# A change to a kernel

A Trainium2 kernel in raw Bass. Each change is traced through the code before it is run; then its result is given, and at the end why.

## The inputs

From the reference program:

~~~python
D_MODEL = 1024
BATCH = 1
SEQ = 1024
DEPTH = 1
N_MLSTM_HEADS = 4
MLSTM_WIDTH = D_MODEL // 2
V_HEAD_DIM = MLSTM_WIDTH // N_MLSTM_HEADS
QK_HEAD_DIM = V_HEAD_DIM // 2
QK_WIDTH = N_MLSTM_HEADS * QK_HEAD_DIM
N_GATES = 4 * N_MLSTM_HEADS
CHUNK = 128
N_FOURIER_GROUPS = 4
FOURIER_WIDTH = D_MODEL - MLSTM_WIDTH
FOURIER_GROUP_DIM = FOURIER_WIDTH // N_FOURIER_GROUPS
MIX_WIDTH = MLSTM_WIDTH + FOURIER_WIDTH
IN_SPLITS = [QK_WIDTH, QK_WIDTH, MLSTM_WIDTH, MLSTM_WIDTH, FOURIER_WIDTH, N_GATES]
IN_COLS = sum(IN_SPLITS)
D_FF = 4 * D_MODEL
N_MOD = 6
ALPHA = (2 * DEPTH) ** 0.25
BETA = (8 * DEPTH) ** -0.25
LN_EPS = 1e-5
_first_inputs = first_inputs
_narrow_inputs = first_inputs
DEPTH_2 = 2
N_HEADS = 8
QK_NOPE = 128
QK_ROPE = 64
V_HEAD = 128
Q_LORA = 384
KV_LORA = 256
ATTN_WIDTH = N_HEADS * V_HEAD
ROPE_THETA = 10000.0
Q_BLOCK = 128
CONV_WIDTH = D_MODEL
CONV_K = 31
RMS_EPS = 1e-6
N_MIXERS = 2
N_MLA = (DEPTH_2 + 1) // 2
N_CONV = DEPTH_2 // 2
HEAD_DIM = 64
def setup_inputs(seed=0):
    out = dict(first_inputs(seed))
    for name, value in second_inputs(seed + 1).items():
        if name != "x":
            out[name + "_2"] = value
    for name, value in third_inputs(seed + 2).items():
        if name != "x":
            out[name + "_3"] = value
    return out
def setup_inputs(seed=0):
    import zlib
    import numpy as np
    out = dict(_drawn_inputs(seed))
    spreads = {}
    factors = {}
    for name, (base, spread) in spreads.items():
        noise = np.random.default_rng([zlib.crc32(name.encode()), seed]).standard_normal(out[name].shape)
        drawn = base * np.exp(spread * noise) if base else spread * noise
        out[name] = __import__('jax').numpy.asarray(drawn.astype(out[name].dtype))
    for name, factor in factors.items():
        out[name] = (out[name] * factor).astype(out[name].dtype)
    return out
~~~

## The kernel

This version passes the check below. Parts that the changes do not touch are left out, as marked.

~~~python
from contextlib import ExitStack
import concourse.bass as bass
from concourse import mybir
F32 = mybir.dt.float32
I32 = mybir.dt.int32
ALU = mybir.AluOpType
ACT = mybir.ActivationFunctionType
AX = mybir.AxisListType
P = 128
SEQ = 1024
D = 1024
NT = SEQ // P
DT = D // P
# ... lines 14 to 18 left out
class Steps:
    def __init__(self, sem, names, rounds=1, base=0):
        self.sem, self.names, self.rounds, self.turn, self.base = sem, names.split(), rounds, 0, base
    def did(self, name):
        assert self.names[self.turn % len(self.names)] == name, (name, self.names, self.turn)
        self.turn += 1
        return self.sem, 1
    def after(self, i, name):
        return self.sem, self.base + i * len(self.names) + (self.names.index(name) + 1)
    def lead(self):
        return self.sem, len(self.names)
    def all(self, lead=0):
        return self.sem, self.base + (self.rounds + lead) * len(self.names)
FF_GROUPS = 4
# ... lines 33 to 59 left out
def build(nc, io, out):
    with ExitStack() as ctx:
        def sb(name, shape, dt=F32):
            return ctx.enter_context(nc.sbuf_tensor(name, shape, dt))
        def sem(name):
            return ctx.enter_context(nc.semaphore(name))
        X = sb("X", [P, DT, SEQ])
        H = sb("H", [P, DT, SEQ])
        ABC = sb("ABC", [P, 3 * DT, SEQ])
        A, B, C = ABC[:, 0:DT, :], ABC[:, DT:2 * DT, :], ABC[:, 2 * DT:3 * DT, :]
        Af, Bf, Cf, Hf = (t[:, :, :].rearrange("p m t -> p (m t)") for t in (A, B, C, H))
# ... lines 71 to 78 left out
        mod = sb("mod", [P, 48])
# ... lines 80 to 86 left out
        weights_landed = [sem(f"weights_landed{s}") for s in range(RING)]
        products_done = sem("products_done")
        banks_free = sem("banks_free")
        params_landed = sem("params_landed")
        x_landed = [sem(f"x_landed{m}") for m in range(DT)]
        ones_ready = sem("ones_ready")
        out_written = [sem(f"out_written{n}") for n in range(2)]
        def steps(tag, names, rounds=1):
            return Steps(sem(tag), names, rounds)
        def order(first, last):
            for p in range(first, last, 2):
                for h in range(2):
                    for m in (p, p + 1):
                        yield m, h
# ... lines 101 to 116 left out
        def linear(pe, name, rhs, first=0, last=None, ready=None, between=None):
            t0, n, chunks = START[name]
            for m, h in order(first, n if last is None else last):
                s = t0 + m
                if h == 0:
                    landed(pe, s, s)
                pe.wait_ge(banks_free, EV_LEAD + count(name, m, h) - 4)
                for k in range(chunks):
                    if between and (m, h, k) in between:
                        between[m, h, k]()
                    if ready and m == first:
                        pe.wait_ge(*ready(k, h))
                    mm = nc.tensor.matmul(bank[:, 2 * (m % 2) + h, :], ring[:, s % RING, k * P:(k + 1) * P],
                                          rhs(k)[:, h * HALF:(h + 1) * HALF],
                                          start=(k == 0), stop=(k == chunks - 1), skip_group_check=bool(between))
                mm.then_inc(products_done, 1)
        def take(eng, name, op, first=0, last=None, between=None):
            for m, h in order(first, START[name][1] if last is None else last):
                eng.wait_ge(products_done, MM_LEAD + count(name, m, h))
                op(bank[:, 2 * (m % 2) + h, :], m, h).then_inc(banks_free, 1)
                if between:
                    between(m, h)
        def taken(name, m=None):
            t0, n, _ = START[name]
            return banks_free, 2 * (t0 + (n if m is None else m)) + EV_LEAD
        def took(name, m, h):
            return banks_free, EV_LEAD + count(name, m, h)
        def half_of(t, m, h):
            return t[:, m, h * HALF:(h + 1) * HALF]
# ... lines 146 to 148 left out
        def norm_steps(slot, kind, names):
            if (slot, kind) not in norm_kinds:
                norm_kinds[slot, kind] = [sem(f"norm{slot}_{kind}"), 0]
            shared = norm_kinds[slot, kind]
            made = Steps(shared[0], names, 1, shared[1])
            shared[1] += len(made.names)
            return made
        class Norm:
            def __init__(self, tag, slot, banks=(4, 6), n=DT, centred=False, affine=False, rows=False, total=False, twin=None, pairs=None, outside=False, bare=False):
                self.slot, self.banks, self.n, self.centred, self.affine = slot, banks, n, centred, affine
# ... lines 159 to 164 stand in the diff
                    self.stat = norm_steps(slot, "stat", "0 1")
                    self.std = norm_steps(slot, "std", "msq0 mean0 0 msq1 mean1 1" if centred else "0 1")
                    self.small = norm_steps(slot, "small", " ".join((f"var{j} floor{j} " if centred else "") + f"rstd{j}" for j in range(2)))
                else:
                    if not outside:
                        self.squared = norm_steps(slot, "squared", " ".join(f"{m}_{h}" for m, h in pairs))
                        kinds = ("s", "q") if centred and not total else ("q",)
                        self.summed = norm_steps(slot, "summed", " ".join(f"{w}{m}_{h}" for m, h in pairs for w in kinds if m))
                    self.stat = norm_steps(slot, "stat", "0 1")
                    names = "moved{0} msq{0} var{0} floor{0} rstd{0}" if centred else "rstd{0}"
                    names = "moved{0} once{0} twice{0} rstd{0} both{0}" if twin else names
                    self.small = norm_steps(slot, "small", " ".join(names.format(j) for j in range(2)))
                    self.std = norm_steps(slot, "std", "0 1")
                    self.spread = norm_steps(slot, "spread", "0 1")
                if bare:
                    return
                self.out = norm_steps(slot, "out", " ".join((f"c{jk} " if centred else "") + f"o{jk}" for jk in halves))
                if affine:
                    self.done = norm_steps(slot, "affine", " ".join(halves))
            def col(self, what, j):
                return norm_cols[:, self.slot % 2, 16 * j + 4 * what:16 * j + 4 * what + 4]
            def ready(self, k, j):
                return self.done.after(0, f"{j}_{k}") if self.affine else self.out.after(0, f"o{j}_{k}")
            def all(self):
                return self.done.all() if self.affine else self.out.all()
        def norm_square(act, N, m, h, src, ready, scale=1.0):
            act.wait_ge(*ready)
            if m == 0:
                dst = N.sq_sum[:, h, :]
            else:
                dst = bank[:, N.banks[0] + h, :]
                if m > 1:
                    act.wait_ge(*N.summed.after(0, f"q{m - 1}_{h}"))
            nc.scalar.activation(dst, src, ACT.Square, scale=scale).then_inc(*N.squared.did(f"{m}_{h}"))
        def norm_add(v, N, m, h, src=None, src0=None, ready=None):
            if m == 0:
                return
            if src is not None:
                v.wait_ge(*ready)
                if m > 1:
                    v.wait_ge(*N.summed.after(0, f"s{m - 1}_{h}"))
                nc.vector.tensor_tensor(N.sum[:, h, :], src0 if m == 1 else N.sum[:, h, :], src, ALU.add
                                        ).then_inc(*N.summed.did(f"s{m}_{h}"))
            v.wait_ge(*N.squared.after(0, f"{m}_{h}"))
            if m > 1:
                v.wait_ge(*N.summed.after(0, f"q{m - 1}_{h}"))
            nc.vector.tensor_tensor(N.sq_sum[:, h, :], N.sq_sum[:, h, :], bank[:, N.banks[0] + h, :], ALU.add
                                    ).then_inc(*N.summed.did(f"q{m}_{h}"))
        def norm_stat(pe, N, j):
            if N is ln_conv:
                pe.wait_ge(*conv_sums.all())
            else:
                pe.wait_ge(*N.summed.after(0, f"q{N.n - 1}_{j}"))
            for what, sums in enumerate((N.sq_sum, N.sum) if N.centred else (N.sq_sum,)):
# ... lines 219 to 222 left out
        def norm_std(act, N, j, eps):
            if N.centred:
# ... lines 225 to 233 left out
        def norm_rstd(v, N, j):
            if N.centred:
# ... lines 236 to 284 left out
        def chain_square(act, N, j, k, dst, src, ready):
            act.wait_ge(*ready)
# ... lines 287 to 314 left out
        def in_sequence(kind, names, rounds=1):
            if kind not in sequences:
                sequences[kind] = [sem(kind), 0]
            shared = sequences[kind]
            made = Steps(shared[0], names, rounds, shared[1])
            shared[1] += rounds * len(made.names)
            return made
        class Seven:
            def __init__(self, pairs, sums, bank0, vector):
# ... lines 324 to 328 left out
                self.dve = in_sequence("seven_vector", " ".join(f"{what}_{j}" for j in range(n) for what in vector(j).split()))
            def bank(self, j, slot):
                return bank[:, (6 * j + slot + self.bank0) % 8, :]
            def tile(self, j, which):
                name, pair = self.pairs[j]
# ... lines 334 to 340 left out
            def after(self, j, what):
                return self.dve.after(0, f"{what}_{j}")
# ... lines 343 to 360 left out
        def seven_product(S, j, slot, lhs, rhs, start=True):
# ... lines 362 to 365 left out
        def seven_products(pe, S, j, rhs, free, ready={}, beside=None):
            def before(product):
                for wait in ready.get(product, []):
                    pe.wait_ge(*wait)
            b11, b21, b22, t1, t2, t3, t4 = rhs
# ... lines 371 to 385 left out
            seven_product(S, j, 2, s2, t2).then_inc(products_done, 1)
            before("p5")
            seven_product(S, j, 3, s1, t1).then_inc(*S.pe.did("p5"))
            before("p7")
            pe.wait_ge(*S.lhs.after(j, "s3"))
            seven_product(S, j, 4, s3, t3).then_inc(*S.pe.did("p7"))
# ... lines 392 to 395 left out
            seven_product(S, j, 4, S.weights(j, 1, 1), t4, start=False).then_inc(products_done, 1)
        def quarter(t, part, h):
            return t[:, 4 * part:4 * part + 4, h * HALF:(h + 1) * HALF]
# ... lines 399 to 403 left out
        if 1 in BLOCKS:
            c_row = C[:, 7, :]
            c_landed = sem("c_landed")
            ada_landed = [sem(f"ada_landed{n}") for n in range(4)]
            ada_order = [8 * (n % 2 == 0) + n // 2 for n in range(16)] + list(range(16, 48))
            ada_slot = lambda n: B[:, n, :] if n < 8 else A[:, n - 8, :] if 13 <= n < 16 else C[:, 2 + (n - 8) % 5, :]
            ada_act = steps("ada_scalar", "silu")
            ada_dve = steps("ada_vector", " ".join(f"tile{n}" for n in range(48)))
            mod_ready = steps("mod_vector", "first second rest")
            x_total = steps("x_total", "s1 s2 s3")
            ln_in = Norm("ln_in", 0, centred=True, outside=True, bare=True)
            IN_ORDER = [(j, k) for first in (0, 4) for j in range(2) for k in range(first, first + 4)]
            in_squared = steps("in_squared", " ".join(f"s{m}" for m in range(DT)))
            in_summed = steps("in_summed", " ".join(f"q{m}" for m in range(1, DT)))
            in_rstd = steps("in_rstd", "0 1")
            in_centred, in_scaled, in_ready = (steps(f"in_{what}", " ".join(f"{j}_{k}" for j, k in IN_ORDER))
                                               for what in ("centred", "scaled", "ready"))
# ... lines 421 to 427 stand in the diff
            gate_products = steps("gate_products", "both")
            folds = steps("folds", " ".join(f"even{g} odd{g}" for g in range(4)))
            channel_dft = steps("channel_dft", "low0 low1 high0 high1 low2 high2 low3 high3 middle")
            channel_taken_v = steps("channel_taken_vector", "low0 low1 high0 high1 middle")
            channel_taken_a = steps("channel_taken_scalar", "low2 high2 low3 high3")
# ... lines 433 to 437 left out
            lstm_landed = sem("lstm_landed")
# ... lines 439 to 457 left out
            x_again = sem("x_again")
            seven_proj = Seven([("proj", p) for p in range(1, 8)], [sums_in(X[:, 6:8, :]), sums_in(B[:, 6:8, :])], 6,
                               lambda j: "c11 v w c22 c12 c21")
            rhs_proj = in_sequence("seven_operands", "t3 t2 t4 t1")
            t3_proj, t2_proj, t4_proj = (fours(X[:, n:n + 2, :]) for n in (0, 2, 4))
            out_gates = steps("out_gates", "g0 g1 g2 g3")
# ... lines 464 to 477 stand in the diff
            chan_dft = kept[:, 0:2 * P]
            spectra = Hf[:, 0:4 * SEQ].rearrange("p (s g n) -> p s g n", s=4, g=4)
            folded = norm_sums.rearrange("p w j t -> p (w j) t")
            folded_in = [kept[:, 2 * P + g * HALF:2 * P + (g + 1) * HALF] if g < 2 else folded[:, g, :] for g in range(4)]
            middle = small[:, 0:4]
# ... lines 483 to 523 left out
        def chain_tensor(pe, name, N1, N2):
            def sums(j, *tiles_):
                for k in tiles_:
                    chain_sum(pe, N2, j, k, half_of(C, k, j), half_of(X, k, j))
            pe.wait_ge(*taken(name))
            sums(0, 0, 1, 2)
            norm_stat(pe, N1, 1)
            sums(0, 3, 4)
            norm_spread(pe, N1, 1)
            sums(0, 5, 6, 7)
            sums(1, *range(DT))
        def chain_scalar(act, name, N1, N2, eps1, eps2, gain, bias, summed, gain2=None, bias2=None):
            def affine(j, *tiles_):
                for k in tiles_:
                    norm_affine(act, N1, j, k, half_of(X, k, j), gain(k), bias(k))
                    chain_square(act, N2, j, k, half_of(C, k, j), half_of(X, k, j), N1.done.after(0, f"{j}_{k}"))
            def affine2(j, *tiles_):
# ... lines 541 to 547 stand in the diff
                if (m, h) == (7, 0):
                    norm_std(act, N1, 0, eps1)
            affine(0, 2, 3, 4)
            norm_std(act, N1, 1, eps1)
            affine(0, 5, 6, 7)
            affine(1, 0, 1, 2, 3)
            chain_std(act, N2, 0, eps2)
            affine(1, 4, 5, 6, 7)
            affine2(0, 0, 1, 2, 3)
            chain_std(act, N2, 1, eps2)
            affine2(0, 4, 5, 6, 7)
            affine2(1, *range(DT))
        def chain_vector(v, name, N1, N2, evict, summed, gain2=None):
            def first(j, *tiles_):
                for k in tiles_:
                    norm_out(v, N1, j, k, half_of(X, k, j), half_of(C, k, j))
            def second(j, *tiles_):
                for k in tiles_:
# ... lines 566 to 575 stand in the diff
            def rest():
                first(0, 2, 3, 4)
                norm_rstd(v, N1, 1)
                first(0, 5, 6, 7)
                first(1, 0, 1, 2, 3)
                chain_rstd(v, N2, 0)
                first(1, 4, 5, 6, 7)
                second(0, 0, 1, 2, 3)
                chain_rstd(v, N2, 1)
                second(0, 4, 5, 6, 7)
                second(1, *range(DT))
            return between, rest
        def b1_sync(sp):
# ... lines 589 to 609 left out
            for name in ["dft", "mix"] + [f"{w}{g}" for g in range(FF_GROUPS) for w in ("up", "down")]:
                stream(sp, name)
        def b1_gpsimd(pool):
# ... lines 613 to 630 left out
            nc.gpsimd.tensor_tensor(t3_proj, quarter(H, 1, 1), quarter(H, 0, 1), ALU.subtract).then_inc(*rhs_proj.did("t3"))
            pool.wait_ge(*rhs_proj.after(0, "t3"))
            nc.gpsimd.tensor_tensor(t2_proj, t3_proj, quarter(H, 0, 0), ALU.add).then_inc(*rhs_proj.did("t2"))
            seven_lhs(pool, S, 0, "s1", "s2")
            pool.wait_ge(*rhs_proj.after(0, "t2"))
            nc.gpsimd.tensor_tensor(t4_proj, quarter(H, 1, 0), t2_proj, ALU.subtract).then_inc(*rhs_proj.did("t4"))
            seven_lhs(pool, S, 0, "s3", "s4")
            pool.wait_ge(*gate_products.all())
            nc.gpsimd.tensor_tensor(quarter(H, 0, 1), quarter(H, 0, 1), quarter(H, 0, 0), ALU.subtract).then_inc(*rhs_proj.did("t1"))
# ... lines 640 to 677 left out
            nc.gpsimd.tensor_tensor(t3_up, quarter(H, 1, 1), quarter(H, 0, 1), ALU.subtract).then_inc(*rhs_up.did("t3"))
            pool.wait_ge(*rhs_up.after(0, "t3"))
            nc.gpsimd.tensor_tensor(t2_up, t3_up, quarter(H, 0, 0), ALU.add).then_inc(*rhs_up.did("t2"))
            seven_lhs(pool, S, 0, "s1", "s2")
            pool.wait_ge(products_done, MM_LEAD + count("up0", 1, 1))
            nc.gpsimd.tensor_tensor(quarter(H, 0, 1), quarter(H, 0, 1), quarter(H, 0, 0), ALU.subtract).then_inc(*rhs_up.did("t1"))
            seven_lhs(pool, S, 0, "s3", "s4")
            pool.wait_ge(*rhs_up.after(0, "t2"))
            nc.gpsimd.tensor_tensor(t4_up, quarter(H, 1, 0), t2_up, ALU.subtract).then_inc(*rhs_up.did("t4"))
            def hidden_sums(g, q):
                low, high = (lambda h: half_of(hid, q, h)), (lambda h: half_of(hid, q + 4, h))
# ... lines 689 to 691 left out
                else:
                    pool.wait_ge(*up_done(g, q, 3))
                nc.gpsimd.tensor_tensor(t3_down[:, q], high(1), low(1), ALU.subtract).then_inc(*rhs_down.did("t3"))
                pool.wait_ge(*rhs_down.after(i, "t3"))
                nc.gpsimd.tensor_tensor(t2_down[:, q], t3_down[:, q], low(0), ALU.add).then_inc(*rhs_down.did("t2"))
                nc.gpsimd.tensor_tensor(low(1), low(1), low(0), ALU.subtract).then_inc(*rhs_down.did("t1"))
                pool.wait_ge(*rhs_down.after(i, "t2"))
                if i:
                    pool.wait_ge(*up_done(g, q, 4))
                nc.gpsimd.tensor_tensor(t4_down[:, q], high(0), t2_down[:, q], ALU.subtract).then_inc(*rhs_down.did("t4"))
# ... lines 702 to 710 stand in the diff
            def token_sums(j, what, rows, first=False):
                for c in range(4):
                    mm = nc.tensor.matmul(bank[:, 4 + j, 4 * what + c:4 * what + c + 1], rows[:, c * P:(c + 1) * P], mean_of[:, 0:1],
                                          start=first and c == 0, stop=True, skip_group_check=True)
                return mm
# ... lines 716 to 744 left out
            proj_rhs = (quarter(H, 0, 0), quarter(H, 1, 0), quarter(H, 1, 1), quarter(H, 0, 1), t2_proj, t3_proj, t4_proj)
            for j in range(7):
                ready = {0: {"p6": [taken("proj", 2), rhs_proj.after(0, "t2")], "p5": [rhs_proj.after(0, "t1")],
                             "p4": [rhs_proj.after(0, "t4")]},
                         1: {"p1": [rows_act.after(0, "z")]}}.get(j, {})
                seven_products(pe, seven_proj, j, proj_rhs, lambda i, slot: seven_proj.after(i, {3: "w", 4: "c21", 7: "c22"}[slot]), ready)
# ... lines 751 to 754 left out
            for s, b in ((0, 0), (1, 0), (0, 1), (1, 1), (2, 0), (2, 1), (3, 0), (3, 1)):
                    half = ("low", "high")[b]
                    if (s, b) == (0, 1):
                        pe.wait_ge(*taken("proj"))
# ... lines 759 to 805 left out
            pe.wait_ge(*taken("dft"))
# ... lines 807 to 895 left out
            linear(pe, "mix", lambda k: (A if k < 4 else B)[:, k, :], 2,
                   between={(6, 1, 4): lambda: norm_stat(pe, ln_mix, 0), (7, 1, 2): lambda: norm_spread(pe, ln_mix, 0)})
            chain_tensor(pe, "mix", ln_mix, ln_ff)
            linear(pe, "up0", lambda k: H[:, k, :], 0, 2, ready=ln_ff.ready)
            up_rhs = (quarter(H, 0, 0), quarter(H, 1, 0), quarter(H, 1, 1), quarter(H, 0, 1), t2_up, t3_up, t4_up)
            down_rhs = (quarter(hid, 0, 0), quarter(hid, 1, 0), quarter(hid, 1, 1), quarter(hid, 0, 1), t2_down, t3_down, t4_down)
            def free(i, slot):
                c = "c" if ff_pairs[i][0][0] == "u" else "t"
                return seven_ff.after(i, {3: "w", 4: f"{c}21", 7: f"{c}22"}[slot])
            for j, (name, q) in enumerate(ff_pairs):
                ready, g = {}, int(name[-1])
                if j == 0:
                    ready = {"p6": [taken("up0", 2), rhs_up.after(0, "t2")], "p5": [rhs_up.after(0, "t1")], "p4": [rhs_up.after(0, "t4")]}
                elif name[0] == "d" and q == 0:
                    last = 4 * g + 3
# ... lines 911 to 919 stand in the diff
            for m in range(DT):
                act.wait_ge(x_landed[m], 16)
                nc.scalar.activation(H[:, m, :], X[:, m, :], ACT.Square).then_inc(*in_squared.did(f"s{m}"))
            for j in range(2):
                norm_std(act, ln_in, j, eps_ln)
            for j in range(2):
                act.wait_ge(*ln_in.spread.after(0, f"{j}"))
                nc.scalar.activation(rstd_rows[:, j * HALF:(j + 1) * HALF], bank[:, 4 + j, :], ACT.Identity).then_inc(*in_rstd.did(f"{j}"))
            for j, k in IN_ORDER:
                act.wait_ge(*mod_ready.after(0, ("first", "second")[k // 4]))
                act.wait_ge(*in_scaled.after(0, f"{j}_{k}"))
                nc.scalar.activation(half_of(H, k, j), half_of(H, k, j), ACT.Identity, scale=mod[:, 8 + k:9 + k], bias=mod[:, k:k + 1]
                                     ).then_inc(*in_ready.did(f"{j}_{k}"))
            act.wait_ge(*ada_dve.after(0, "tile15"))
            take(act, "proj", lambda ps, m, h: nc.scalar.activation(
                half_of(A, m, h), ps, ACT.Identity, scale=par("q_scale", m)), 0, 2)
# ... lines 936 to 1015 left out
            chain_scalar(act, "mix", ln_mix, ln_ff, eps_ln, eps_ln, lambda m: par("ln1_g", m), lambda m: par("ln1_b", m),
                         lambda m, h: took("mix", m, h), lambda m: mod[:, 32 + m:33 + m], lambda m: mod[:, 24 + m:25 + m])
            take(act, "up0", lambda ps, m, h: nc.scalar.activation(
                half_of(hid, 4 * m, h), ps, ACT.Relu, bias=par("b_ff1", 4 * m)), 0, 2)
            for j, (name, q) in enumerate(ff_pairs):
                act.wait_ge(*seven_ff.done(j, 1))
                if j >= 2:
# ... lines 1023 to 1029 stand in the diff
            for m in range(1, DT):
                v.wait_ge(*in_squared.after(0, f"s{m}"))
                if m > 1:
                    v.wait_ge(*in_summed.after(0, f"q{m - 1}"))
                nc.vector.tensor_tensor(sq_sum, H[:, 0, :] if m == 1 else sq_sum, H[:, m, :], ALU.add).then_inc(*in_summed.did(f"q{m}"))
            v.wait_ge(*ada_act.all())
            def ada(first, last):
                for n in range(first, last):
                    v.wait_ge(ada_landed[n % 4], 16 * (n // 4 + 1))
                    m = ada_order[n]
                    nc.vector.tensor_tensor_reduce(ada_slot(n), ada_slot(n), c_row, 1.0, par("b_ada", m), ALU.mult, ALU.add,
                                                   mod[:, m:m + 1]).then_inc(*ada_dve.did(f"tile{n}"))
                if last > first:
                    v.wait_ge(*ada_dve.after(0, f"tile{last - 1}"))
            def centred(j, first):
# ... lines 1045 to 1052 left out
            nc.vector.tensor_scalar(mod[:, 8:12], mod[:, 8:12], 1.0, None, ALU.add).then_inc(*mod_ready.did("first"))
            v.wait_ge(*in_summed.all())
            centred(0, 0)
            ada(8, 10)
            centred(1, 0)
            ada(10, 16)
            nc.vector.tensor_scalar(mod[:, 12:16], mod[:, 12:16], 1.0, None, ALU.add).then_inc(*mod_ready.did("second"))
            centred(0, 4)
            centred(1, 4)
# ... lines 1062 to 1110 left out
            for j in range(7):
                S = seven_proj
                p2, p6, p5, p7, p3 = (S.bank(j, n) for n in range(1, 6))
# ... lines 1114 to 1140 left out
                v.wait_ge(*S.pe.after(j, "p5"))
# ... lines 1142 to 1160 left out
                if j == 3:
                    nc.vector.tensor_scalar(mod[:, 16:24], mod[:, 16:24], 1.0, None, ALU.add)
                    nc.vector.tensor_scalar(mod[:, 32:48], mod[:, 32:48], 1.0, None, ALU.add).then_inc(*mod_ready.did("rest"))
# ... lines 1164 to 1195 left out
            v.wait_ge(*taken("dft"))
# ... lines 1197 to 1213 left out
            for n in range(-1, CELLS):
# ... lines 1215 to 1228 left out
                if n >= 0:
# ... lines 1230 to 1249 left out
                    for ready in {12: ripe[0:2], 14: ripe[2:4], 15: ripe[4:6]}.get(n, ()):
                        v.wait_ge(*head_pool.after(0, f"sum{ready}"))
                        head_stat(ready)
# ... lines 1253 to 1279 left out
            v.wait_ge(banks_free, taken("mix", 0)[1])
            between, rest = chain_vector(v, "mix", ln_mix, ln_ff, lambda m, h: None, lambda m, h: took("mix", m, h))
            take(v, "mix", lambda ps, m, h: nc.vector.scalar_tensor_tensor(
                half_of(C, m, h), ps, mod[:, m + 16:m + 17], half_of(X, m, h), ALU.mult, ALU.add), between=between)
            rest()
            residual_gain = small[:, 24:32]
            nc.vector.tensor_tensor(residual_gain, par("b_ff2", 0, 8), mod[:, 40:48], ALU.mult).then_inc(*residual_ready.did("gain"))
            v.wait_ge(*residual_ready.after(0, "gain"))
            for m in range(DT):
                last = nc.vector.tensor_scalar(C[:, m, :], X[:, m, :], ALPHA_1, residual_gain[:, m:m + 1], ALU.mult, ALU.add)
            last.then_inc(*residual_ready.did("sum"))
            for m, h in order(0, 2):
                v.wait_ge(*took("up0", m, h))
                part = half_of(hid, 4 * m, h)
# ... lines 1294 to 1296 left out
            for j, (name, q) in enumerate(ff_pairs):
                p2, p6, p5, p7, p3 = (S.bank(j, n) for n in range(1, 6))
                part, whole, turned_ = v_part[:, j % 2, :], w_part[:, j % 2, :], down_part[:, j % 2, :]
                g = int(name[-1])
                def final(product, base, m, h, to=None):
                    c = f"{m + 1}{h + 1}"
                    if name[0] == "u":
                        tile_ = q + 4 * m
                        dst = half_of(hid, tile_, h)
# ... lines 1306 to 1309 left out
                    else:
# ... lines 1311 to 1313 left out
                        nc.vector.scalar_tensor_tensor(half_of(C, tile_, h), to, mod[:, tile_ + 40:tile_ + 41], half_of(C, tile_, h),
# ... lines 1315 to 1320 left out
                v.wait_ge(*S.pe.after(j, "p5"))
                v.wait_ge(*S.after(j, "v"))
                nc.vector.tensor_tensor(whole, part, p5, ALU.add).then_inc(*S.did("w", j))
                v.wait_ge(*S.pe.after(j, "p7"))
                v.wait_ge(*S.after(j, "w"))
                final(p7, whole, 1, 1, turned_)
                v.wait_ge(*S.pe.after(j, "p3"))
# ... lines 1328 to 1337 stand in the diff
            rms_kv = Norm("rms_kv", 1, banks=(6,), n=2, pairs=[(0, 0), (0, 1), (1, 0), (1, 1)])
            rms_conv = Norm("rms_conv", 0, banks=(4,))
            ln_conv = Norm("ln_conv", 0, centred=True, affine=True, outside=True)
            rms_last = Norm("rms_last", 0, banks=(4,))
            rms_in3 = Norm("rms_in3", 1, banks=(6,), twin=rms_last)
            mla_landed = sem("mla_landed")
            x_middle = nc.dram_tensor("x_middle", (P, DT, SEQ), F32, kind="Internal").ap()
            middle_kept, middle_back = sem("middle_kept"), sem("middle_back")
            seven_mla = Seven([("mla_in", p) for p in range(4, 7)], [sums_in(X[:, 6:8, :]), sums_in(A[:, 6:8, :])], 0,
                              lambda j: "c11 v w c22 c12 c21")
            rhs_mla = in_sequence("seven_operands", "t3 t2 t4 t1")
# ... lines 1349 to 1355 left out
            def head_names(first, start, step, tail):
                names = list(first)
# ... lines 1358 to 1364 left out
            def when(condition, *names):
                return list(names) if condition else []
# ... lines 1367 to 1383 left out
            q_swapped = sem("q_swapped")
# ... lines 1385 to 1428 left out
        def b2_gpsimd(pool):
            pool.wait_ge(*rms_mla.stat.all())
            pool.dma_start(kept[:, 0:9 * P], io["mla_const"]).then_inc(mla_landed, 16)
            pool.dma_start(positions, io["positions"].partition_broadcast(P)).then_inc(mla_landed, 16)
            pool.wait_ge(*ln_out.done.all())
            pool.dma_start(x_middle, X[:, :, :]).then_inc(middle_kept, 16)
            pool.wait_ge(*rms_mla.out.all())
            pool.wait_ge(middle_kept, 16)
            S = seven_mla
            nc.gpsimd.tensor_tensor(t3_mla, quarter(H, 1, 1), quarter(H, 0, 1), ALU.subtract).then_inc(*rhs_mla.did("t3"))
            pool.wait_ge(*rhs_mla.after(0, "t3"))
            nc.gpsimd.tensor_tensor(t2_mla, t3_mla, quarter(H, 0, 0), ALU.add).then_inc(*rhs_mla.did("t2"))
            pool.wait_ge(*rhs_mla.after(0, "t2"))
            nc.gpsimd.tensor_tensor(t4_mla, quarter(H, 1, 0), t2_mla, ALU.subtract).then_inc(*rhs_mla.did("t4"))
            seven_lhs(pool, S, 0, "s1", "s2", "s3", "s4")
            pool.wait_ge(products_done, MM_LEAD + count("mla_in", 7, 1))
            nc.gpsimd.tensor_tensor(quarter(H, 0, 1), quarter(H, 0, 1), quarter(H, 0, 0), ALU.subtract).then_inc(*rhs_mla.did("t1"))
# ... lines 1446 to 1458 left out
            def shared_taps(c):
                for k in range(1, SHARED):
# ... lines 1461 to 1463 left out
                    nc.gpsimd.tensor_tensor(C[:, c, :], C[:, c, :], conv_parts[k % 2], ALU.add).then_inc(*conv_pool.did(f"tap{k}"))
# ... lines 1465 to 1467 left out
            for c in range(1, DT):
# ... lines 1469 to 1473 left out
                nc.gpsimd.tensor_tensor(sum_, C[:, 0, :] if c == 1 else sum_, C[:, c, :], ALU.add).then_inc(*conv_sums.did(f"s{c}"))
                nc.gpsimd.tensor_tensor(sq_sum, sq_sum, conv_squares[c % 2], ALU.add).then_inc(*conv_sums.did(f"q{c}"))
            for h in range(2):
                for m in range(DT):
                    pool.wait_ge(*ln_conv.ready(m, h))
                    nc.gpsimd.tensor_tensor(half_of(C, m, h), half_of(C, m, h), half_of(B, m, h), ALU.mult
                                            ).then_inc(*conv_gated.did(f"{h}_{m}"))
        def b2_tensor(pe):
# ... lines 1482 to 1496 left out
            chain_tensor(pe, "down3", ln_out, rms_mla)
            linear(pe, "mla_in", lambda k: H[:, k, :], ready=rms_mla.ready,
                   between={(6, 0, 3): latent_stats, (7, 0, 4): latent_spreads}, last=8)
            mla_rhs = (quarter(H, 0, 0), quarter(H, 1, 0), quarter(H, 1, 1), quarter(H, 0, 1), t2_mla, t3_mla, t4_mla)
            for j in range(3):
                ready = {0: {"p1": [taken("mla_in", 8)], "p6": [rhs_mla.after(0, "t2")], "p5": [rhs_mla.after(0, "t1")],
# ... lines 1503 to 1506 left out
            pe.wait_ge(*taken("mla_in"))
# ... lines 1508 to 1632 left out
            pe.wait_ge(*taken("mla_heads"))
            linear(pe, "mla_out", lambda k: B[:, k, :],
                   between={(6, 1, 4): lambda: norm_stat(pe, rms_conv, 0), (7, 1, 2): lambda: norm_spread(pe, rms_conv, 0)})
# ... lines 1636 to 1638 left out
            linear(pe, "conv_in", lambda k: H[:, k, :], ready=rms_conv.ready,
                   between={(0, 0, 4): lambda: norm_stat(pe, rms_conv, 1), (1, 0, 2): lambda: norm_spread(pe, rms_conv, 1),
# ... lines 1641 to 1649 left out
            linear(pe, "conv_out", lambda k: C[:, k, :], ready=lambda k, h: conv_gated.after(0, f"{h}_{k}"),
                   between={(6, 1, 4): lambda: two_stats(0), (7, 1, 3): lambda: two_spreads(0)})
        def b2_scalar(act):
# ... lines 1653 to 1746 left out
            def convolved(c):
# ... lines 1748 to 1750 left out
                nc.scalar.activation(C[:, c, :], conv_rows(c), ACT.Identity).then_inc(*conv_act.did("copied"))
# ... lines 1752 to 1761 left out
            act.wait_ge(*taken("conv_in", 16))
# ... lines 1763 to 1781 left out
        def b2_vector(v):
# ... lines 1783 to 1817 left out
            for j in range(3):
                S = seven_mla
                p2, p6, p5, p7, p3 = (S.bank(j, n) for n in range(1, 6))
# ... lines 1821 to 1830 left out
                v.wait_ge(*S.pe.after(j, "p5"))
# ... lines 1832 to 1898 left out
            take(v, "mla_out", lambda ps, m, h: nc.vector.tensor_tensor(half_of(X, m, h), half_of(X, m, h), ps, ALU.add),
                 between=attended)
# ... lines 1901 to 1921 left out
            for c in range(DT):
# ... lines 1923 to 1937 left out
                nc.vector.tensor_tensor(conv_rows(c), conv_rows(c), C[:, c, :], ALU.add).then_inc(*conv_dve.did("joined"))
# ... lines 1939 to 1965 left out
        if 3 in BLOCKS:
            rms_ff3 = Norm("rms_ff3", 0, banks=(4,))
            x_spilled, mix_spilled, x_back, mix_back = (sem(n) for n in ("x_spilled", "mix_spilled", "x_back", "mix_back"))
            heads_landed, rwkv_landed, masks_landed, lnx_landed = (
                sem(n) for n in ("heads_landed", "rwkv_landed", "masks_landed", "lnx_landed"))
            bias_landed = [[sem(f"bias_landed{e}_{n}") for n in range(2)] for e in range(2)]
# ... lines 1972 to 2089 left out
            x_back_high = sem("x_back_high")
# ... lines 2091 to 2093 left out
            gated3 = sem("gated3")
            silu_sb = kept[:, :].rearrange("p (b h t) -> p b h t", b=2, h=2)
            x_mixed = nc.dram_tensor("x_mixed", (P, DT, SEQ), F32, kind="Internal").ap()
            mixed_spilled = sem("mixed_spilled")
# ... lines 2098 to 2107 left out
            residual_back = [sem(f"residual_back{n}") for n in range(2)]
# ... lines 2109 to 2121 left out
            def down_operands(eng, made, chunks):
                b11, b12, b21, b22 = (hidden(part, h, chunks) for part in range(2) for h in range(2))
                eng.tensor_tensor(t3_d[:, chunks], b22, b12, ALU.subtract).then_inc(*made.did("t3"))
                yield made.after(0, "t3")
                eng.tensor_tensor(t2_d[:, chunks], t3_d[:, chunks], b11, ALU.add).then_inc(*made.did("t2"))
                eng.tensor_tensor(b12, b12, b11, ALU.subtract).then_inc(*made.did("t1"))
                yield made.after(0, "t2")
                eng.tensor_tensor(t4_d[:, chunks], b21, t2_d[:, chunks], ALU.subtract).then_inc(*made.did("t4"))
# ... lines 2130 to 2151 left out
        def b3_gpsimd(pool):
# ... lines 2153 to 2161 left out
            pool.dma_start(attention_kept, C[:, 0:4, :]).then_inc(mix_spilled, 16)
# ... lines 2163 to 2166 left out
            pool.wait_ge(*taken("rw3"))
# ... lines 2168 to 2176 left out
            pool.dma_start(C[:, 0:4, :], attention_kept).then_inc(mix_back, 16)
# ... lines 2178 to 2182 left out
            for first, last in ((0, 6), (6, DT)):
                pool.wait_ge(*took("mix3", last - 1, 1))
# ... lines 2185 to 2187 left out
            nc.gpsimd.tensor_tensor(t3_gu, quarter(H, 1, 1), quarter(H, 0, 1), ALU.subtract).then_inc(*rhs_gu.did("t3"))
            pool.wait_ge(*rhs_gu.after(0, "t3"))
            nc.gpsimd.tensor_tensor(t2_gu, t3_gu, quarter(H, 0, 0), ALU.add).then_inc(*rhs_gu.did("t2"))
            seven_lhs(pool, seven_gu, 0, "s1", "s2")
            pool.wait_ge(*rhs_gu.after(0, "t2"))
            nc.gpsimd.tensor_tensor(t4_gu, quarter(H, 1, 0), t2_gu, ALU.subtract).then_inc(*rhs_gu.did("t4"))
            seven_lhs(pool, seven_gu, 0, "s3", "s4")
            pool.wait_ge(products_done, MM_LEAD + count("gu3", 1, 1))
            nc.gpsimd.tensor_tensor(quarter(H, 0, 1), quarter(H, 0, 1), quarter(H, 0, 0), ALU.subtract).then_inc(*rhs_gu.did("t1"))
# ... lines 2197 to 2230 left out
        def b3_tensor(pe):
# ... lines 2232 to 2249 left out
            linear(pe, "qkv3", lambda k: H[:, k, :], ready=rms_in3.ready,
                   between={(0, 0, 4): lambda: two_stats3(pe), (1, 0, 3): lambda: two_spreads3(pe),
                            (8, 0, 3): qk_sums, (8, 1, 0): lambda: qk_spread(0, 1), (9, 1, 0): lambda: qk_spread(2, 3),
                            (10, 0, 0): lambda: qk_spread(4, 5), (11, 0, 0): lambda: qk_spread(6, 7)})
            pe.wait_ge(*taken("qkv3"))
            def head_rows(n, src, rows, steps_, selects, squares, ready, scaled):
# ... lines 2256 to 2261 left out
                pe.wait_ge(*ready)
# ... lines 2263 to 2393 left out
            linear(pe, "rw3", lambda k: H[:, k, :],
                   between={(2, 1, 0): norm_sums3, (4, 0, 4): lambda: norm_spreads3(0, 1), (4, 1, 0): lambda: norm_spreads3(2, 3),
                            (5, 1, 0): lambda: bonus_sums3(0, 1), (6, 1, 4): lambda: bonus_sums3(2, 3)})
            pe.wait_ge(*rw_zero.all())
            pe.wait_ge(*taken("rw3"))
# ... lines 2399 to 2547 left out
            linear(pe, "mix3", lambda k: C[:, k, :], 2,
                   between={(6, 1, 4): lambda: norm_stat(pe, rms_ff3, 0), (7, 1, 2): lambda: norm_spread(pe, rms_ff3, 0)})
            t0 = START["gu3"][0]
            pe.wait_ge(*taken("mix3"))
            for m, h in order(0, 2):
# ... lines 2553 to 2555 left out
                for k in range(DT):
# ... lines 2557 to 2560 left out
                    if m == 0:
                        pe.wait_ge(*rms_ff3.ready(k, h))
# ... lines 2563 to 2589 left out
            for j in range(4):
# ... lines 2591 to 2607 left out
                if j == 0:
                    pe.wait_ge(*rhs_low.after(0, "t2"))
                    pe.wait_ge(*rhs_high.after(0, "t2"))
                down_product(j, "p6", s2, t2_d).then_inc(*down_pe.did("p6"))
                if j == 0:
                    pe.wait_ge(*rhs_low.after(0, "t1"))
                    pe.wait_ge(*rhs_high.after(0, "t1"))
                down_product(j, "p5", s1, hidden(0, 1)).then_inc(*down_pe.did("p5"))
# ... lines 2616 to 2619 left out
                if j == 0:
                    pe.wait_ge(*rhs_low.after(0, "t4"))
                    pe.wait_ge(*rhs_high.after(0, "t4"))
# ... lines 2623 to 2625 left out
        def b3_scalar(act):
            def squares(m, h):
                if m < DT:
                    act.wait_ge(*took("qkv3", m, h))
                    nc.scalar.activation(half_of(C, m, h), half_of(A, m, h), ACT.Square).then_inc(*qk_act.did(f"{m}_{h}"))
# ... lines 2631 to 2646 left out
            def out_kept(n):
# ... lines 2648 to 2650 left out
                nc.scalar.activation(C[:, pair, now], out_rows, ACT.Identity).then_inc(*dil_act.did(f"kept{n}"))
# ... lines 2652 to 2707 left out
            act.wait_ge(*taken("rwl"))
# ... lines 2709 to 2711 left out
            act.wait_ge(*taken("lora3"))
# ... lines 2713 to 2737 left out
            act.wait_ge(*taken("rw3"))
# ... lines 2739 to 2810 left out
        def b3_vector(v):
# ... lines 2812 to 2887 left out
            def key(m):
                v.wait_ge(*shifted(2 + m, 1))
                v.wait_ge(*prep_act.after(0, f"kk{m}"))
                v.wait_ge(*took("lora3", 4 + m, 1))
# ... lines 2892 to 2929 left out
            for m in range(4):
                v.wait_ge(*took("lora3", m, 1))
# ... lines 2932 to 2934 left out
            v.wait_ge(*taken("lora3"))
# ... lines 2936 to 3045 left out
            take(v, "mix3", lambda ps, m, h: nc.vector.tensor_tensor(half_of(X, m, h), half_of(X, m, h), ps, ALU.add),
                 between=mixed3)
# ... lines 3048 to 3054 left out
            for j in range(21):
                S, pair = seven_gu, j + 1
                p2, p6, p5, p7, p3 = (S.bank(j, n) for n in range(1, 6))
# ... lines 3058 to 3064 left out
                v.wait_ge(*S.pe.after(j, "p5"))
                v.wait_ge(*S.after(j, "v"))
                nc.vector.tensor_tensor(whole, part, p5, ALU.add).then_inc(*S.did("w", j))
# ... lines 3068 to 3082 left out
            for j in range(4):
# ... lines 3084 to 3102 left out
                v.wait_ge(*down_pe.after(j, "p5"))
# ... lines 3104 to 3174 left out
def _host_arrays(i):
# ... lines 3176 to 3181 left out
    if 1 in BLOCKS:
# ... lines 3183 to 3186 left out
        for kind in range(2):
# ... lines 3188 to 3199 left out
        up, down = _tiles_of(f("w_ff1")[0]), _tiles_of(f("w_ff2")[0], DT)
# ... lines 3201 to 3313 left out
~~~

## The check

Each version is built for the chip and then run in the instruction-level simulator with its race detector on. The run must end, and the outputs must be finite and agree with the reference within bounds. A version can fail by a data race, a semaphore race, a deadlock, NaN or inf, wrong values, a read of memory that it has not written, or a refusal by the build. The simulator fills memory that was never written with NaN and refuses most reads of bytes that still belong to an earlier tile.

## Change 1, to the kernel above

~~~diff
--- before.py
+++ after.py
@@ -159,6 +159,7 @@
                 self.rows, self.total, self.twin = rows, total, twin
                 self.sq_sum, self.sum = norm_sums[:, slot % 2], norm_sums[:, 1]
                 pairs = pairs or [(m, h) for m, h in order(0, n + n % 2) if m < n]
+                self.pairs = pairs
                 halves = [f"{j}_{k}" for j in range(2) for k in range(n)]
                 if rows:
                     self.squared = norm_steps(slot, "squared", " ".join(halves))
@@ -421,7 +422,8 @@
             rstd_rows = A[:, 4, :]
             ln_mix = Norm("ln_mix", 0, centred=True, affine=True)
             ln_ff = Norm("ln_ff", 1, centred=True, affine=True, rows=True)
-            ln_out = Norm("ln_out", 0, centred=True, affine=True)
+            ln_out = Norm("ln_out", 0, centred=True, affine=True,
+                          pairs=[(m, 0) for m in range(7)] + [(0, 1), (1, 1), (2, 1), (7, 0)] + [(m, 1) for m in range(3, 8)])
             rms_mla = Norm("rms_mla", 1, rows=True)
             gates_landed = sem("gates_landed")
             fourier_landed = sem("fourier_landed")
@@ -464,14 +466,17 @@
             residual_ready = steps("residual_ready", "gain sum")
             first_squared = sem("first_squared")
             hid = A
-            ff_pairs = [(f"{kind}{g}", q) for g in range(FF_GROUPS) for kind in ("up", "down") for q in range(4)][1:-4]
+            ff_pairs = [(f"{kind}{g}", q) for g in range(FF_GROUPS) for kind in ("up", "down") for q in range(4)][1:-1]
             seven_ff = Seven(ff_pairs, [sums_in(X[:, 6:8, :]), kept.rearrange("p (s n) -> p s n", s=4)], 4,
                              lambda j: "c11 v w c22 c12 c21" if ff_pairs[j][0][0] == "u" else "t11 v w t22 t12 t21")
             rhs_up = in_sequence("seven_operands", "t3 t2 t1 t4")
-            rhs_down = in_sequence("seven_operands", "t3 t2 t1 t4", 4 * (FF_GROUPS - 1))
+            rhs_down = in_sequence("seven_operands", "t3 t2 t1 t4", 4 * FF_GROUPS)
+            hid_restored = sem("hid_restored")
             t3_up, t2_up, t4_up = (fours(X[:, n:n + 2, :]) for n in (0, 2, 4))
             t3_down, t2_down, t4_down = (fours(B[:, n:n + 2, :]) for n in (0, 2, 4))
             down_part = B[:, 7, :].rearrange("p (n t) -> p n t", n=2)
+            def last_summed(m, h):
+                return taken("down3", 6) if m < 6 else took("down3", m, h)
             def up_done(g, q, n):
                 return banks_free, EV_LEAD + 2 * START[f"up{g}"][0] + 4 * q + n
             gate_w = Cf[:, 0:SEQ].rearrange("p (k n) -> p k n", k=DT)
@@ -541,7 +546,7 @@
                 if N2.affine:
                     for k in tiles_:
                         norm_affine(act, N2, j, k, half_of(H, k, j), gain2(k), bias2(k))
-            for m, h in order(0, DT):
+            for m, h in N1.pairs:
                 if (m, h) == (7, 1):
                     affine(0, 0, 1)
                 norm_square(act, N1, m, h, half_of(C, m, h), summed(m, h))
@@ -566,10 +571,21 @@
                     if k == 0 and j == 0:
                         v.wait_ge(*N1.done.all())
                     norm_out(v, N2, j, k, half_of(H, k, j), half_of(X, k, j), gain2(k) if gain2 else None)
+            def sum_until(m, h):
+                while to_sum:
+                    a, b = to_sum.pop(0)
+                    norm_add(v, N1, a, b, half_of(C, a, b), half_of(C, 0, b), summed(a, b))
+                    if (a, b) == (m, h):
+                        break
+            to_sum = list(N1.pairs)
             def between(m, h):
                 evict(m, h)
-                norm_add(v, N1, m, h, half_of(C, m, h), half_of(C, 0, h), summed(m, h))
+                sum_until(m, h)
+                if (m, h) == (6, 0) and to_sum[0][1]:
+                    sum_until(2, 1)
                 if (m, h) == (7, 0):
+                    if to_sum[0] == (3, 1):
+                        sum_until(4, 1)
                     norm_rstd(v, N1, 0)
                 if (m, h) == (6, 1):
                     first(0, 0, 1)
@@ -702,9 +718,11 @@
             hidden_sums(0, 0)
             for j in range(1, len(ff_pairs)):
                 name, q = ff_pairs[j - 1]
-                if j >= 2 and ff_pairs[j - 2][0][0] == "u" and ff_pairs[j - 2][0] != "up3":
+                if j >= 2 and ff_pairs[j - 2][0][0] == "u":
                     hidden_sums(int(ff_pairs[j - 2][0][2:]), ff_pairs[j - 2][1])
                 seven_lhs(pool, S, j, "s1", "s2", "s3", "s4")
+            pool.wait_ge(*S.pe.after(len(ff_pairs) - 1, "p5"))
+            nc.gpsimd.tensor_tensor(quarter(hid, 0, 1), quarter(hid, 0, 1), quarter(hid, 0, 0), ALU.add).then_inc(hid_restored, 1)
         def b1_tensor(pe):
             pe.wait_ge(ones_ready, 1)
             x_sum, sq_sum = norm_sums[:, 1], norm_sums[:, 0]
@@ -911,9 +929,9 @@
                     ready = {"p1": [up_done(g, 3, 1)], "p2": [up_done(g, 3, 4)], "p6": [rhs_down.after(last, "t2")],
                              "p5": [rhs_down.after(last, "t1")], "p4": [rhs_down.after(last, "t4")]}
                 seven_products(pe, seven_ff, j, up_rhs if name[0] == "u" else down_rhs, free, ready)
-            linear(pe, "down3", lambda k: hid[:, k, :],
+            linear(pe, "down3", lambda k: hid[:, k, :], 6,
                    between={(6, 1, 4): lambda: norm_stat(pe, ln_out, 0), (7, 1, 2): lambda: norm_spread(pe, ln_out, 0)},
-                   ready=lambda k, h: up_done(3, 3, 1 if k < 4 and h == 0 else 4))
+                   ready=lambda k, h: (hid_restored, h))
         def b1_scalar(act):
             act.wait_ge(c_landed, 16)
             nc.scalar.activation(c_row, c_row, ACT.Silu).then_inc(*ada_act.did("silu"))
@@ -1023,7 +1041,7 @@
                     act.wait_ge(banks_free, EV_LEAD + 2 * seven_ff.tile(j - 2, 0) + 4)
                 nc.scalar.activation(v_part[:, j % 2, :], seven_ff.bank(j, 0), ACT.Identity).then_inc(*seven_ff.act.did("p1"))
             chain_scalar(act, "down3", ln_out, rms_mla, eps_ln, eps_rms, lambda m: par("ln2_g", m), lambda m: par("ln2_b", m),
-                         lambda m, h: took("down3", m, h))
+                         last_summed)
         def b1_vector(v):
             sq_sum = norm_sums[:, 0].rearrange("p j t -> p (j t)")
             v.wait_ge(*in_squared.after(0, "s0"))
@@ -1328,10 +1346,10 @@
                 final(p3, whole, 0, 1, whole)
                 v.wait_ge(*S.done(j, 4))
                 final(p7, part, 1, 0, part)
-            between, rest = chain_vector(v, "down3", ln_out, rms_mla, lambda m, h: None, lambda m, h: took("down3", m, h),
+            between, rest = chain_vector(v, "down3", ln_out, rms_mla, lambda m, h: None, last_summed,
                                   lambda m: par("mla_norm_g", m))
             take(v, "down3", lambda ps, m, h: nc.vector.scalar_tensor_tensor(
-                half_of(C, m, h), ps, mod[:, m + 40:m + 41], half_of(C, m, h), ALU.mult, ALU.add), between=between)
+                half_of(C, m, h), ps, mod[:, m + 40:m + 41], half_of(C, m, h), ALU.mult, ALU.add), 6, between=between)
             rest()
         if 2 in BLOCKS:
             rms_q = Norm("rms_q", 0, banks=(4,), n=3)
~~~

### Trace

1. The diff, in order.
- `Norm` keeps `self.pairs`.
- `ln_out` gets its own order: (0..6,0), (0,1), (1,1), (2,1), (7,0), (3..7,1).
- `ff_pairs` ends at `[1:-1]` instead of `[1:-4]`. `rhs_down` gets 16 rounds, and `hid_restored` and `last_summed` are new.
- `chain_scalar` squares in `N1.pairs` order.
- `chain_vector` adds through `sum_until`, with extra adds at (6,0) and (7,0).
- The pool makes `hidden_sums` for up3 too, and restores `quarter(hid, 0, 1)` at the end.
- `linear` and `take` of "down3" start at 6. `ready` becomes `(hid_restored, h)`.
- Both chains of "down3" use `last_summed`.

2. `ff_pairs` now has 30 entries: up0 q1..3 at j=0..2, down0 at 3..6, up1 at 7..10, down1 at 11..14, up2 at 15..18, down2 at 19..22, up3 at 23..26, down3 q0..2 at 27..29. Pool trips: j=25 makes `hidden_sums(3,0)`, and j=28 makes `hidden_sums(3,3)`. That gives 16 calls of four increments, equal to `4 * FF_GROUPS` rounds. `last = 4 * g + 3` is 15 for down3, inside the range. The lhs for j=27 is made before `hidden_sums(3,3)`, the same spacing as down0 at j=3 and 4. Counts agree.

3. Is the restore ordered? "t1" overwrote `low(1)` with `low(1) - low(0)`. The pool waits `S.pe.after(29, "p5")`, and p5 is the product with `t1`, so the printed reader of that quarter has finished. PE waited for t1 before p5 at j=27, so the pool's own earlier write is complete too. The sum returns the old value up to rounding. Both operands are in SBUF, which GpSimd may use.

4. `ready=lambda k, h: (hid_restored, h)`: at h=0 the wait is for 0 and passes at once. Those reads are `hid[:, k, 0:HALF]`, which neither t1 nor the restore writes, and PE already waited `up_done(3,3,4)` at j=27. At h=1 the wait is for 1, on tile (6,1); (7,1) follows on the same queue. This closes.

5. Banks: the last Seven trip, j=29, has base (174+4)%8 = 2, so slots 0..5 lie in banks 2..7. Trip j=28 has base 4, with slots 4 and 5 in banks 0 and 1. `linear` writes (6,0) to bank 0 after 12+1-4 = 9 down3 evictions, hence after all 8 of j=27 and j=28. (7,0) goes to bank 2, p1 of j=29, after 10 evictions. p1 is copied by the scalar engine into `v_part`; the step that consumes that copy is in omitted lines, though the names place it ahead of the first eviction. Squares other than those of m = 0 go to banks 4 and 5 after `taken("down3", 6)`, 12 evictions. No conflict is visible. The tile numbering of a down pair is in omitted lines; `last_summed` supposes 0..5 are covered.

6. `sum_until` by hand for ln_mix: pairs are (0,0),(1,0),(0,1),(1,1),..., the same order as `take`, so one add per call. At (6,0) `to_sum[0]` is (7,0), whose h is 0; at (7,0) it is (6,1), not (3,1). The old behaviour remains.

7. `sum_until` for ln_out: `between(6,0)` adds (0,0)..(6,0), then (0,1),(1,1),(2,1). The scalar side squares these in the same order without needing (7,0). `between(7,0)` adds (7,0); `to_sum[0]` is then (3,1), so `sum_until(4,1)` runs before `norm_rstd(v, N1, 0)`. `between(6,1)` adds (5,1),(6,1), and `between(7,1)` adds (7,1). Step names match `squared` and `summed`, so the assertions hold.

8. Can the vector engine get through `sum_until(4,1)`? `norm_add` for (3,1) has `v.wait_ge(*N.squared.after(0, "3_1"))`. On the scalar queue the order is square (7,0), then `if (m, h) == (7, 0): norm_std(act, N1, 0, eps1)`, then square (3,1). So the vector's add waits until the scalar engine is past `norm_std(0)`.

9. What does `norm_std(0)` wait for? Its body is omitted, but the step names fix its place. For a centred norm without rows, `small` is "moved0 msq0 var0 floor0 rstd0 moved1 ...", and `std` is "0 1". `Steps.did` asserts the names in build order, and each engine's program is built as a separate function. If the scalar function made moved0..floor0 and then moved1, the assertion would meet "rstd0" instead. So all of `small` belongs to one engine; `norm_rstd(v, N, j)` makes rstd, so the vector engine makes var and floor there too. `norm_std` takes `eps` and is the square root between floor and rstd, so it must wait for floor0. GpSimd could not move PSUM statistics in any case, as the Trainium skill's PSUM page states.

10. The cycle on the queues:
- Scalar: `norm_std(0)` needs floor0.
- Vector: floor0 is in `norm_rstd(v, N1, 0)`, placed after `sum_until(4, 1)`.
- Vector: the add of (3,1) needs square "3_1".
- Scalar: square "3_1" is queued behind `norm_std(0)`.

The Trainium skill's PSUM page says ScalarE and VectorE queues are strict FIFO, so neither can step over. PE does not break it: `norm_stat(0)` at (6,1,4) needs only q7_0, which is done. In the version before, `norm_add(7,0)` was followed directly by `norm_rstd(0)`, and no later square stood between.

11. Other places: the waits of `sum_until(2,1)` at (6,0) name squares that the scalar engine makes before (7,0), so no second cycle is there. `norm_spread` at (7,1,2) on PE needs rstd0 and stalls with the rest.

12. Forecast: the run stops at the end of "down3", with the vector engine waiting for square 3_1 and the scalar engine waiting for floor0, on every schedule. The remaining doubt is that the body of `norm_std` is not printed. No race or space fault was met earlier.

Verdict before the run: it deadlocks (chance of passing: 9 in 100).

### Result

The version deadlocked.

~~~text
DeadlockException: Deadlock detected!
simulate(): machine quiescent with 41 timeline(s) still parked — deadlock:
  Core 0: DVE waits for ACT, ACT waits for DVE.
  Core 0: DVE is stuck at I-19649 (EventSemaphore, just before kernel.py:212): norm0_sq
~~~

## Trying a fix

Steps 8 to 10 found this cycle. In the failing file, line 212 is the square add in `norm_add`; the cut `norm0_sq` fits `norm0_squared`. Moving the scalar root behind square (4,1) supplies both squares and keeps the vector's early adds.

~~~diff
--- before.py
+++ after.py
@@ -551,5 +551,5 @@
                     affine(0, 0, 1)
                 norm_square(act, N1, m, h, half_of(C, m, h), summed(m, h))
-                if (m, h) == (7, 0):
+                if (m, h) == ((4, 1) if N1 is ln_out else (7, 0)):
                     norm_std(act, N1, 0, eps1)
             affine(0, 2, 3, 4)
~~~

Scalar now makes squares (3,1) and (4,1) before it waits for floor0, so `sum_until(4, 1)` ends and `norm_rstd` follows. Square (5,1) needs only q4_1, already added. `ln_mix` keeps its place and no step count moves. The remaining risk lies in code first reached now: the unprinted tile numbering of the down pairs and the end of the restore, which could show wrong values or a race. Chance of passing: 85 in 100.

The patched version passed the check.

The pass bears out moving `norm_std` alone: a cure that keeps the early adds and gives up only issuing that root straight after square (7,0). `ln_mix` is unchanged, and the check asked for no other change. In the forecast, "needs only q4_1" is too narrow: square (5,1) also has `act.wait_ge(*ready)`, met already by the same `taken("down3", 6)`. The words "code first reached now" are wrong. The vector engine comes to `between(7,0)` only after its down pairs, and the restore waits only for p5 of j=29, which is outside the cycle, so both were reached before the deadlock; only the check of their values was still to come. The patched version was not run on a chip.

## Why change 1 failed

The deciding rule is strict FIFO for the ScalarE and VectorE queues, from the Trainium skill's PSUM page: a wait at the head of either queue holds everything behind it. The starting kernel was protected because its call for (7,0) made a single `norm_add` and then `norm_rstd`, so before `norm_rstd(0)` the vector engine needed no square from behind `norm_std(0)`. A chip would hang as well (not run).

The trace in hindsight. The forecast of a deadlock was right, and steps 8 to 10 decided it.

Step 7 is loose about m = 0: `norm_add` returns at once for (0,0) and (0,1), so those two calls add nothing and wait for nothing. The cycle does not turn on this.

Step 9 inferred the unprinted wait of `norm_std` from step names and `did`. The message names no semaphore for ACT, but the patched version moves `norm_std` alone on the scalar queue and passes, which shows that the scalar engine's wait in the cycle stands in `norm_std`. That this wait is for floor0 still rests on left-out lines. Step 5 left the tile numbering of the down pairs and the use of `v_part` open. The pass, with values within bounds and no race found, speaks for both.

To carry over. When a change moves work on one engine ahead of a step that another engine waits for, list the other engine's queue up to that wait, and check that everything of that queue which the moved work needs, directly or through a third engine, stands before it.
